# A change to a kernel

A Trainium2 kernel in Tile. Each change is traced through the code before it is run; then its result is given, and at the end why.

## The inputs

From the reference program:

~~~python
D_MODEL = 1024
BATCH = 1
SEQ = 256
DEPTH = 1
N_MIXERS = 4
NORM_EPS = 1e-6
NEG_INF = -1e30
F32 = jnp.float32
MOBA_HEADS = 16
MOBA_HEAD_DIM = D_MODEL // MOBA_HEADS
MOBA_BLOCK = 256
MOBA_TOPK = 3
MOBA_Q_CHUNK = 16
RWKV_HEAD_DIM = 64
RWKV_HEADS = D_MODEL // RWKV_HEAD_DIM
RWKV_DECAY_LORA = 64
RWKV_AAA_LORA = 64
RWKV_GATE_LORA = 160
RWKV_GN_EPS = 64e-5
RWKV_N_MIX = 6
SSD_D_INNER = 2 * D_MODEL
SSD_HEAD_DIM = 64
SSD_HEADS = SSD_D_INNER // SSD_HEAD_DIM
SSD_GROUPS = 4
SSD_STATE = 128
SSD_CONV = 4
SSD_CHUNK = 128
SSD_CONV_DIM = SSD_D_INNER + 2 * SSD_GROUPS * SSD_STATE
SSD_IN_DIM = SSD_D_INNER + SSD_CONV_DIM + SSD_HEADS
SSD_NORM_EPS = 1e-5
CONF_KERNEL = 31
CONF_LN_EPS = 1e-5
D_FF = 2816
FFN_CONV = 3
kernel_name = 'hybrid_moba_rwkv7_ssd_conformer'
~~~

The reference program's inputs, by name, type and shape:

~~~text
x: float32 [1, 256, 1024]
norm_mix: float32 [1, 1024]
norm_ffn: float32 [1, 1024]
norm_final: float32 [1024]
ffn_w_up: float32 [1, 1024, 5632]
ffn_conv_w: float32 [1, 3, 5632]
ffn_conv_b: float32 [1, 5632]
ffn_w_down: float32 [1, 2816, 1024]
moba_w_qkv: float32 [1, 1024, 3072]
moba_w_o: float32 [1, 1024, 1024]
rwkv_mu: float32 [0, 6, 1024]
rwkv_w_rkv: float32 [0, 3, 1024, 1024]
rwkv_w0: float32 [0, 1024]
rwkv_w1: float32 [0, 1024, 64]
rwkv_w2: float32 [0, 64, 1024]
rwkv_a0: float32 [0, 1024]
rwkv_a1: float32 [0, 1024, 64]
rwkv_a2: float32 [0, 64, 1024]
rwkv_g1: float32 [0, 1024, 160]
rwkv_g2: float32 [0, 160, 1024]
rwkv_k_k: float32 [0, 1024]
rwkv_k_a: float32 [0, 1024]
rwkv_r_k: float32 [0, 16, 64]
rwkv_gn_w: float32 [0, 1024]
rwkv_gn_b: float32 [0, 1024]
rwkv_w_o: float32 [0, 1024, 1024]
ssd_w_in: float32 [0, 1024, 5152]
ssd_conv_w: float32 [0, 4, 3072]
ssd_conv_b: float32 [0, 3072]
ssd_dt_bias: float32 [0, 32]
ssd_a_log: float32 [0, 32]
ssd_d: float32 [0, 32]
ssd_norm_w: float32 [0, 2048]
ssd_w_out: float32 [0, 2048, 1024]
conf_w_pw1: float32 [0, 1024, 2048]
conf_b_pw1: float32 [0, 2048]
conf_dw_w: float32 [0, 31, 1024]
conf_dw_b: float32 [0, 1024]
conf_ln_w: float32 [0, 1024]
conf_ln_b: float32 [0, 1024]
conf_w_pw2: float32 [0, 1024, 1024]
conf_b_pw2: float32 [0, 1024]
~~~

## The kernel

This version passes the check below.

~~~python
from contextlib import ExitStack
import concourse.bass as bass
import concourse.tile as tile
from concourse import mybir
from concourse._compat import with_exitstack
F32 = mybir.dt.float32
F32R = mybir.dt.float32r
BF16 = mybir.dt.bfloat16
AF = mybir.ActivationFunctionType
ALU = mybir.AluOpType
AX = mybir.AxisListType
P = 128
S = 256
D = 1024
KT = D // P
NP = 8
DFF = 2816
NC = DFF // P
EPS = 1e-6
NPRM = 16 + 4 * 44
NEG = -1e30
BIG = 3e38
QSCALE = 0.125
START = [
    "QH1", "HV0", "HV1", "QL1", "LV0", "SS0", "V0", "LV1", "SS1", "QH0", "RS", "V1", "HQ0", "BC", "V2", "KF0", "KF1",
    "KH0", "QL0", "KL0", "HQ1", "LQ0", "V3", "LQ1", "VH1", "VH0", "VL1", "VL0"
]
LAST = [
    "KH-", "Ha0", "W0", "QL-", "OL-", "Hb1", "KL-", "La0", "SC", "MX", "Hw30", "Lb1", "Ha1", "E0", "E1", "La1",
    "RC", "N1", "TR6", "TH6", "TL6", "W2", "W1", "Hb0", "Lw30", "N0", "PV6", "Hw50", "TR7", "W3", "Lb0", "Hw40",
    "Lw40", "TH7", "TL7", "OH6", "Hw60", "Lw50", "OL6", "PV7", "OH7", "OL7", "Hc0", "Hw70", "Lw60", "Lc0", "W4",
    "Lw70"
]
SCHED = [
    ("OL", 1), ("KH", 1), ("QL", 1), ("H0", 0), ("KL", 1), ("L0", 0), ("A", 0), ("TR", 0), ("H1", 0),
    ("SC", 0), ("TH", 0), ("MX", 0), ("E0", 0), ("E1", 0), ("TL", 0), ("RC", 0), ("QH", 0), ("L1", 0),
    ("N0", 0), ("B", 0), ("KF", 0), ("N1", 0), ("H2", 0), ("PV", 0), ("OH", 0), ("L2", 0)
]
@with_exitstack
def hybrid_layer(ctx: ExitStack, tc: tile.TileContext, a):
    nc = tc.nc
    pe, dve, act, pool = nc.tensor, nc.vector, nc.scalar, nc.gpsimd
    cst = ctx.enter_context(tc.tile_pool(name="cst", bufs=1))
    wp = ctx.enter_context(tc.tile_pool(name="wp", bufs=1))
    wk = ctx.enter_context(tc.tile_pool(name="wk", bufs=2))
    ps = ctx.enter_context(tc.tile_pool(name="ps", bufs=1, space=bass.MemoryType.PSUM))
    ctx.enter_context(tc.manual_schedule())
    def f32(t):
        return t.bitcast(F32)
    def psA():
        return ps.tile([P, 512], F32, name="psA", tag="A", bufs=4)
    def psS(i):
        return ps.tile([P, 512], F32, name=f"psS{i}", tag=f"S{i}")
    def psT():
        return ps.tile([P, 2, 512], F32, name="psT", tag="T")
    ones = cst.tile([P, P], F32, name="ones")
    pool.memset(ones, 1.0)
    ident = cst.tile([P, P], F32, name="ident")
    pool.affine_select(out=ident, in_=ones, pattern=[[-1, P]], compare_op=ALU.is_equal,
                       fill=0.0, base=0, channel_multiplier=1)
    mask = cst.tile([P, S], F32, name="mask")
    pool.memset(mask, 0.0)
    pool.affine_select(out=mask[:, P:S], in_=mask[:, P:S], pattern=[[-1, P]], compare_op=ALU.is_ge,
                       fill=NEG, base=0, channel_multiplier=1)
    neghalf = cst.tile([P, 2], F32, name="neghalf")
    pool.memset(neghalf, -0.5)
    pads = [[cst.tile([P, S + 2], F32, name=f"pad{i}{g}") for g in range(2)] for i in range(2)]
    for i in range(2):
        for g in range(2):
            pool.memset(pads[i][g][:, 0:2], 0.0)
    KMh = [cst.tile([P, 2, S], F32R, name=f"KMh{i}") for i in range(2)]
    KMl = [cst.tile([P, 2, S], F32R, name=f"KMl{i}") for i in range(2)]
    for i in range(2):
        for t in (KMh[i], KMl[i]):
            pool.memset(f32(t[64:P, 0, :]), 0.0)
            pool.memset(f32(t[0:64, 1, :]), 0.0)
    x_sb = cst.tile([P, 2, D], F32, name="x_sb")
    head = cst.tile([P, NPRM + 3 * KT * S], F32, name="head")
    prm = head[:, :NPRM]
    first = head[:, NPRM:].rearrange("p (i k s) -> p i k s", i=3, k=KT)
    XTr = first[:, 0]
    x1 = XTr.rearrange("p (t k) s -> p t (k s)", t=2)
    XT = cst.tile([P, KT, 2, S], F32R, name="XT")
    XTh, XTl = XT[:, :, 0, :], XT[:, :, 1, :]
    R = cst.tile([P, S], F32, name="R")
    st = cst.tile([P, 32], F32, name="st")
    nc.sync.dma_start(head[:, NPRM - 16:NPRM + S], a["head"][:, NPRM - 16:])
    nc.scalar.dma_start(first[:, 1, 0, :], a["first"][:, 0, 1, :])
    nc.sync.dma_start(first[:, 2, 0, :], a["first"][:, 0, 2, :])
    for k in range(1, KT):
        if k < 3:
            nc.sync.dma_start(first[:, 0:2, k, :], a["first"][:, k, 0:2])
            nc.sync.dma_start(first[:, 2, k, :], a["first"][:, k, 2])
        else:
            nc.sync.dma_start(first[:, :, k, :], a["first"][:, k])
    act.activation(st[:, 31:32], neghalf[:, 0:1], AF.Exp)
    wps = psA()
    warm = nc.const_aps.tensor(1.0, [P, 512], BF16)
    for i in range(8):
        pe.matmul(wps, warm[:, :P], warm, start=True, stop=True)
    flat = head[:, NPRM:].rearrange("p (i c) -> p i c", i=3)
    raws = [flat[:, 1], flat[:, 2]] + [wp.tile([P, 2048], F32, name=f"raw{i}") for i in range(2)]
    free = [2, 3]
    def hi2():
        return wp.tile([P, 2048], F32R, name="whi", tag="whi", bufs=2)
    def lo2():
        return wp.tile([P, 2048], F32R, name="wlo", tag="wlo", bufs=2)
    def raw1():
        return wp.tile([P, 1024], F32, name="rawd", tag="rawd", bufs=3)
    def hi1():
        return wp.tile([P, 1024], F32R, name="dhi", tag="dhi", bufs=3)
    def lo1():
        return wp.tile([P, 1024], F32R, name="dlo", tag="dlo", bufs=3)
    live = {2048: 0, 1024: 0}
    cap = {2048: 4, 1024: 3}
    pumping = [None]
    class Unit:
        def __init__(self, src, size, pieces):
            self.src, self.size, self.n, self.left, self.hi = src, size, pieces, pieces, None
        def load(self, pieces=1):
            if self.size == 2048:
                self.slot = free.pop(0)
            self.raw = raws[self.slot] if self.size == 2048 else raw1()
            live[self.size] += 1
            w = self.size // pieces
            for i in range(pieces):
                nc.sync.dma_start(self.raw[:, i * w:(i + 1) * w], self.src[:, i * w:(i + 1) * w])
            return self
        def alloc(self, hi=None, lo=None):
            if hi is not None:
                self.hi, self.lo = hi, lo
                return
            self.hi = hi2() if self.size == 2048 else hi1()
            self.lo = lo2() if self.size == 2048 else lo1()
        def sl(self, i):
            w = self.size // self.n
            return slice(i * w, (i + 1) * w)
        def hi_cols(self, c):
            act.activation(self.hi[:, c], self.raw[:, c], AF.Copy)
        def lo_cols(self, c):
            dve.tensor_sub(self.lo[:, c], self.raw[:, c], f32(self.hi[:, c]))
        def split_hi(self, i):
            if self.hi is None:
                self.alloc()
            self.hi_cols(self.sl(i))
        def split_lo(self, i):
            self.lo_cols(self.sl(i))
            self.left -= 1
            if not self.left:
                self.done()
        def done(self):
            if self.size == 2048:
                free.append(self.slot)
            live[self.size] -= 1
            if pumping[0]:
                pumping[0]()
        def split(self, i):
            self.split_hi(i)
            self.split_lo(i)
        def v(self, t, k):
            return t.rearrange("p (k c) -> p k c", k=k)
    QK = [Unit(a["wqk"][j - 2] if j > 1 else None, 2048, 2) for j in range(NP)]
    VW = [Unit(a["wv"][i], 2048, 2) for i in range(4)]
    WO = [Unit(a["wo"][j], 1024, 1) for j in range(NP)]
    UP = [Unit(a["wup"][c], 2048, 2) for c in range(NC)]
    DN = [Unit(a["wdn"][c], 1024, 1) for c in range(NC)]
    for j in range(2):
        QK[j].slot = j
        live[2048] += 1
    VW[0].load(2)
    nc.sync.dma_start(head[:, :NPRM - 16], a["head"][:, :NPRM - 16])
    VW[1].load(2)
    for t in range(2):
        nc.sync.dma_start(x_sb[:, t, :], a["x"][t * P:(t + 1) * P, :])
    cw = prm[:, 0:132].rearrange("p (j c) -> p j c", j=3)
    cb = prm[:, 132:176]
    g1 = prm[:, 176:184]
    g2 = prm[:, 184:192]
    def mm3(out, l, r, first, last):
        (lh, ll), (rh, rl) = l, r
        pe.matmul(out, lh, rh, start=first, stop=False)
        pe.matmul(out, lh, rl, start=False, stop=False)
        pe.matmul(out, ll, rh, start=False, stop=last)
    def gain_hi(k, src, g):
        act.activation(XTh[:, k, :], src, AF.Copy, scale=g[:, k:k + 1])
    def gain_lo(k, src, g):
        dve.scalar_tensor_tensor(XTl[:, k, :], src, g[:, k:k + 1], f32(XTh[:, k, :]),
                                 op0=ALU.mult, op1=ALU.subtract)
    def proj(out, unit, k, off):
        h, l = unit.v(unit.hi, KT), unit.v(unit.lo, KT)
        mm3(out[:, :S], (h[:, k, off:off + P], l[:, k, off:off + P]), (XTh[:, k, :], XTl[:, k, :]),
            k == 0, k == KT - 1)
    def ssq(src, col, junk):
        act.activation(junk, src, AF.Square, accum_out=st[:, col:col + 1])
    def rstd(cin, cout, n=1):
        dve.tensor_scalar(st[:, cin:cin + n], st[:, cin:cin + n], 1.0 / D, EPS, op0=ALU.mult, op1=ALU.add)
        pool.tensor_tensor(st[:, cout:cout + n], st[:, cin:cin + n], neghalf[:, :n], op=ALU.pow)
    def bcast_R(c, alloc):
        rp = alloc()
        for t in range(2):
            pe.transpose(rp[:, t * P:(t + 1) * P], st[:, c + t:c + t + 1].to_broadcast([P, P]), ident)
        act.activation(R, rp[:, :S], AF.Copy)
    Vh = wp.tile([P, 2, D], F32R, name="Vh")
    Vl = wp.tile([P, 2, D], F32R, name="Vl")
    OTh = wp.tile([P, NP, S], F32R, name="OTh")
    OTl = wp.tile([P, NP, S], F32R, name="OTl")
    qps, kps, SP, PR, PT, OP = {}, {}, {}, {}, {}, {}
    KF, QH, QL = {}, {}, {}
    rows = [slice(0, 64), slice(64, P)]
    def q_hi(j):
        QH[j] = wk.tile([P, S], F32R, name="QH", tag="mh", bufs=3)
        act.activation(QH[j], qps[j][:, :S], AF.Copy)
    def q_lo(j):
        QL[j] = wk.tile([P, S], F32R, name="QL", tag="ml", bufs=3)
        dve.tensor_sub(QL[j], qps[j][:, :S], f32(QH[j]))
    def k_evac(j):
        KF[j] = wk.tile([P, S], F32, name="KF", tag="QT")
        dve.tensor_mul(KF[j], kps[j][:, :S], R)
    def k_hi(j):
        for h in range(2):
            act.activation(KMh[j % 2][rows[h], h, :], KF[j][rows[h], :], AF.Copy)
    def k_lo(j):
        for h in range(2):
            dve.tensor_sub(KMl[j % 2][rows[h], h, :], KF[j][rows[h], :], f32(KMh[j % 2][rows[h], h, :]))
    def scores(j):
        kh, kl = KMh[j % 2], KMl[j % 2]
        SP[j] = []
        for t in range(2):
            q, n = slice(t * P, (t + 1) * P), (t + 1) * P
            SP[j].append(psS(t)[:, :2 * n].rearrange("p (h s) -> p h s", h=2))
            mm3(SP[j][t], (QH[j][:, q], QL[j][:, q]), (kh[:, :, :n], kl[:, :, :n]), True, True)
    mx, sm = {}, {}
    def softmax_dve(j):
        PR[j] = wk.tile([P, 2, 384], F32, name="PR")
        mx[j] = wk.tile([P, 4], F32, name="mx")
        for t in range(2):
            c = slice(0, P) if t == 0 else slice(P, P + S)
            for h in range(2):
                dve.tensor_tensor_reduce(PR[j][:, h, c], SP[j][t][:, h, :], mask[:, P:S] if t == 0 else mask,
                                         st[:, 4 + t:5 + t], BIG, ALU.add, ALU.min,
                                         mx[j][:, 2 * t + h:2 * t + h + 1])
    def softmax_exp(j, t):
        if t == 0:
            sm[j] = wk.tile([P, 8], F32, name="sm")
        c = slice(0, P) if t == 0 else slice(P, P + S)
        for h in range(2):
            i = 2 * t + h
            act.activation(PR[j][:, h, c], PR[j][:, h, c], AF.Exp, scale=-1.0,
                           bias=mx[j][:, i:i + 1], accum_out=sm[j][:, i:i + 1])
    def softmax_recip(j):
        dve.reciprocal(sm[j][:, 4:8], sm[j][:, 0:4])
    def softmax_norm(j, t):
        for h in range(2):
            r = sm[j][:, 4 + 2 * t + h:5 + 2 * t + h]
            if t == 0:
                act.activation(PR[j][:, h, 0:P], PR[j][:, h, 0:P], AF.Copy, scale=r)
            else:
                dve.tensor_scalar(PR[j][:, h, P:P + S], PR[j][:, h, P:P + S], r, None, op0=ALU.mult)
    def transp(j):
        PT[j] = psT()
        for h in range(2):
            for b in range(3):
                pe.transpose(PT[j][:, h, b * P:(b + 1) * P], PR[j][:, h, b * P:(b + 1) * P], ident)
    pth, ptl = {}, {}
    def pt_hi(j):
        pth[j] = wk.tile([P, 2, 384], F32R, name="pth", bufs=1)
        ptl[j] = wk.tile([P, 2, 384], F32R, name="ptl", bufs=1)
        act.activation(pth[j], PT[j][:, :, 0:384], AF.Copy)
    def pt_lo(j):
        dve.tensor_sub(ptl[j], PT[j][:, :, 0:384], f32(pth[j]))
    def pv(j, alloc=None):
        OP[j] = (alloc or psA)()
        o = OP[j].rearrange("p (h q) -> p h q", h=2)
        OP[j] = o
        c = slice(j * P, (j + 1) * P)
        mm3(o, (Vh[:, 0, c], Vl[:, 0, c]), (pth[j][:, :, 0:S], ptl[j][:, :, 0:S]), True, False)
        mm3(o[:, :, P:S], (Vh[:, 1, c], Vl[:, 1, c]), (pth[j][:, :, S:384], ptl[j][:, :, S:384]), False, True)
    def o_hi(j):
        for h in range(2):
            r = slice(64 * h, 64 * h + 64)
            act.activation(OTh[r, j, :], OP[j][r, h, :], AF.Copy)
    def o_lo(j):
        for h in range(2):
            r = slice(64 * h, 64 * h + 64)
            dve.tensor_sub(OTl[r, j, :], OP[j][r, h, :], f32(OTh[r, j, :]))
    def v_mm(half, part, vp, ts=(0, 1), kks=range(4)):
        u = VW[2 * half + part]
        h, l = u.v(u.hi, 4), u.v(u.lo, 4)
        for t in ts:
            for kk in kks:
                k = 4 * part + kk
                tk = slice(t * P, (t + 1) * P)
                mm3(vp[t], (XTh[:, k, tk], XTl[:, k, tk]), (h[:, kk, :], l[:, kk, :]), k == 0, k == KT - 1)
    def v_hi(half, vp, t):
        c = slice(half * 512, (half + 1) * 512)
        act.activation(Vh[:, t, c], vp[t], AF.Copy, scale=st[:, 2 + t:3 + t])
    def v_lo(half, vp, t):
        c = slice(half * 512, (half + 1) * 512)
        dve.scalar_tensor_tensor(Vl[:, t, c], vp[t], st[:, 2 + t:3 + t], f32(Vh[:, t, c]),
                                 op0=ALU.mult, op1=ALU.subtract)
    def qproj(j):
        qps[j] = psA()
        for k in range(KT):
            proj(qps[j], QK[j], k, 0)
    def kproj(j):
        kps[j] = psA()
        for k in range(KT):
            proj(kps[j], QK[j], k, P)
    for j in range(2):
        qps[j], kps[j] = psA(), psA()
        QK[j].alloc()
    for k in range(KT):
        c = slice(S * k, S * k + S)
        if k == 0:
            dve.tensor_scalar(XTh[:, k, :], XTr[:, k, :], g1[:, k:k + 1], None, op0=ALU.mult)
        else:
            gain_hi(k, XTr[:, k, :], g1)
        for j in range(2):
            act.activation(QK[j].hi[:, c], first[:, 1 + j, k, :], AF.Copy)
        gain_lo(k, XTr[:, k, :], g1)
        for j in range(2):
            dve.tensor_sub(QK[j].lo[:, c], first[:, 1 + j, k, :], f32(QK[j].hi[:, c]))
        outs = [(o[j], QK[j], off) for j in range(2) for o, off in ((qps, 0), (kps, P))]
        for some in ((outs[:2], outs[2:]) if k < 3 else (outs,)):
            for o, u, off in some:
                pe.matmul(o[:, :S], u.v(u.hi, KT)[:, k, off:off + P], XTh[:, k, :], start=k == 0, stop=False)
            for o, u, off in some:
                pe.matmul(o[:, :S], u.v(u.hi, KT)[:, k, off:off + P], XTl[:, k, :], start=False, stop=False)
            for o, u, off in some:
                pe.matmul(o[:, :S], u.v(u.lo, KT)[:, k, off:off + P], XTh[:, k, :], start=False, stop=k == KT - 1)
    QK[0].done()
    QK[1].done()
    VW[0].alloc(OTh.rearrange("p j s -> p (j s)"), OTl.rearrange("p j s -> p (j s)"))
    for i in range(2):
        VW[0].split(i)
    t01 = psT()
    vp = [t01[:, 0, :], t01[:, 1, :]]
    def halves(u, key):
        return {f"{n}{key}{i}": (lambda f=f, i=i: f(i)) for n, f in (("H", u.split_hi), ("L", u.split_lo)) for i in range(u.n)}
    def scales():
        rstd(0, 2, 2)
        dve.tensor_scalar(st[:, 4:6], st[:, 2:4], -QSCALE, None, op0=ALU.mult)
    start = {"V0": lambda: v_mm(0, 0, vp), "V1": lambda: v_mm(0, 1, vp, (0,), (0, 1)), "V2": lambda: v_mm(0, 1, vp, (0,), (2, 3)),
             "V3": lambda: v_mm(0, 1, vp, (1,)), "KH0": lambda: k_hi(0), "KL0": lambda: k_lo(0),
             "RS": scales, "BC": lambda: bcast_R(2, lambda: psS(0)), **halves(VW[1], "V"), **halves(QK[2], "Q")}
    for i in range(2):
        start |= {f"QH{i}": lambda i=i: q_hi(i), f"QL{i}": lambda i=i: q_lo(i), f"KF{i}": lambda i=i: k_evac(i),
                  f"SS{i}": lambda i=i: ssq(x_sb[:, i, :], i, x1[:, i, :]),
                  f"VH{i}": lambda i=i: v_hi(0, vp, i), f"VL{i}": lambda i=i: v_lo(0, vp, i)}
    QK[2].load(2)
    for name in START:
        start[name]()
    order = [QK[3], QK[4], QK[5], VW[2], VW[3], QK[6], QK[7]] + WO[:3] + UP[:3] + WO[3:] + [UP[3], DN[0]]
    for c in range(4, NC):
        order += [UP[c], DN[c - 3]]
    order += DN[NC - 3:]
    def pump():
        while order and live[order[0].size] < cap[order[0].size]:
            order.pop(0).load()
    pumping[0] = pump
    pump()
    def steps(a_mm, b_mm, j, s_j, t_j, nxt):
        nxt = [(u, i) for u in nxt for i in range(u.n)]
        d = {"A": a_mm, "B": b_mm, "SC": lambda: scores(s_j), "MX": lambda: softmax_dve(s_j),
             "E0": lambda: softmax_exp(s_j, 0), "E1": lambda: softmax_exp(s_j, 1),
             "RC": lambda: softmax_recip(s_j), "N0": lambda: softmax_norm(s_j, 0), "N1": lambda: softmax_norm(s_j, 1),
             "KH": lambda: k_hi(s_j + 1), "KL": lambda: k_lo(s_j + 1)}
        for n, (u, i) in enumerate(nxt):
            d[f"H{n}"], d[f"L{n}"] = (lambda u=u, i=i: u.split_hi(i)), (lambda u=u, i=i: u.split_lo(i))
        if j is not None:
            d |= {"QH": lambda: q_hi(j), "QL": lambda: q_lo(j), "KF": lambda: k_evac(j)}
        if t_j is not None:
            d |= {"TR": lambda: transp(t_j), "TH": lambda: pt_hi(t_j), "TL": lambda: pt_lo(t_j), "PV": lambda: pv(t_j),
                  "OH": lambda: o_hi(t_j), "OL": lambda: o_lo(t_j)}
        return d
    ticks = [{}]
    def tick(*args):
        ticks.append(steps(*args))
        for name, lag in SCHED:
            ticks[-1 - lag].get(name, lambda: None)()
    def qk_tick(j, *args):
        tick(lambda: qproj(j), lambda: kproj(j), j, *args)
    qk_tick(2, 0, None, [QK[3]])
    qk_tick(3, 1, 0, [QK[4]])
    qk_tick(4, 2, 1, [QK[5]])
    qk_tick(5, 3, 2, [VW[2]])
    vp = [psA(), psA()]
    def v1_b():
        v_mm(1, 1, vp)
        for t in range(2):
            v_hi(1, vp, t)
            v_lo(1, vp, t)
    for i in range(2):
        VW[3].split(i)
    tick(lambda: v_mm(1, 0, vp), v1_b, None, 4, 3, [QK[6]])
    qk_tick(6, 5, 4, [QK[7], WO[0]])
    qk_tick(7, 6, 5, [WO[1], WO[2]])
    acc = {}
    for h in range(2):
        for t in range(2):
            acc[t, h] = psA()
    def wo_mm(j, t, half):
        ts = slice(t * P, (t + 1) * P)
        hs = slice(half * 512, (half + 1) * 512)
        mm3(acc[t, half], (OTh[:, j, ts], OTl[:, j, ts]), (WO[j].hi[:, hs], WO[j].lo[:, hs]), j == 0, j == NP - 1)
    def wo_all(j):
        for half in range(2):
            for t in range(2):
                wo_mm(j, t, half)
    def flat2(t):
        return t.rearrange("p a b -> p (a b)")
    def up_alloc(c):
        if c % 4 == 2:
            UP[c].alloc(flat2(Vh), flat2(Vl))
        elif c % 4 == 3:
            UP[c].alloc(flat2(OTh), flat2(OTl))
    def up2():
        up_alloc(2)
        UP[2].split_hi(0)
    last = {f"{k}-": f for k, f in ticks[-1].items()}
    for u, key in [(UP[0], "a"), (UP[1], "b")] + [(WO[i], f"w{i}") for i in range(3, NP)]:
        last |= halves(u, key)
    for i in range(5):
        last[f"W{i}"] = lambda i=i: wo_all(i)
    last |= {"SC": lambda: scores(7), "MX": lambda: softmax_dve(7), "E0": lambda: softmax_exp(7, 0),
             "E1": lambda: softmax_exp(7, 1), "RC": lambda: softmax_recip(7), "N0": lambda: softmax_norm(7, 0),
             "N1": lambda: softmax_norm(7, 1), "Hc0": up2, "Lc0": lambda: UP[2].split_lo(0)}
    for i in (6, 7):
        last |= {f"TR{i}": lambda i=i: transp(i), f"TH{i}": lambda i=i: pt_hi(i), f"TL{i}": lambda i=i: pt_lo(i),
                 f"PV{i}": lambda i=i: pv(i, lambda: psS(i - 6)), f"OH{i}": lambda i=i: o_hi(i), f"OL{i}": lambda i=i: o_lo(i)}
    for name in LAST:
        last[name]()
    gps = {}
    t01 = psT()
    xt = [[t01[:, 0, :], t01[:, 1, :]], [psS(0), psS(1)]]
    def residual(t, half):
        hs = slice(half * 512, (half + 1) * 512)
        dve.tensor_add(x1[:, t, hs], acc[t, half], x_sb[:, t, hs])
    def xtr(half, t):
        v = [b.rearrange("p (k s) -> p k s", k=2) for b in xt[half]]
        for k in range(4):
            pe.transpose(v[k // 2][:, k % 2, t * P:(t + 1) * P], x1[:, t, (4 * half + k) * P:(4 * half + k + 1) * P], ident)
    def xsplit(half, ks):
        v = [b.rearrange("p (k s) -> p k s", k=2) for b in xt[half]]
        for k in ks:
            gain_hi(4 * half + k, v[k // 2][:, k % 2, :], g2)
        for k in ks:
            gain_lo(4 * half + k, v[k // 2][:, k % 2, :], g2)
    def wide(c):
        return 3 <= c < NC - 1
    def up(c, g, ks):
        if (c, g) not in gps:
            gps[c, g] = psA()
        for k in ks:
            if not wide(c):
                proj(gps[c, g], UP[c], k, g * P)
                continue
            h, l = (UP[c].v(t, KT)[:, k, g * P:(g + 1) * P] for t in (UP[c].hi, UP[c].lo))
            pe.matmul(gps[c, g], h, XT[:, k], start=k == 0, stop=False)
            pe.matmul(gps[c, g][:, :S], l, XTh[:, k, :], start=False, stop=k == KT - 1)
    for t in range(2):
        wo_mm(5, t, 0)
        wo_mm(6, t, 0)
    for t in range(2):
        wo_mm(7, t, 0)
        residual(t, 0)
    wo_mm(5, 0, 1)
    xtr(0, 0)
    wo_mm(6, 0, 1)
    xtr(0, 1)
    wo_mm(7, 0, 1)
    xsplit(0, (0, 1))
    residual(0, 1)
    xsplit(0, (2, 3))
    UP[2].split_hi(1)
    ssq(x1[:, 0, :], 8, x_sb[:, 0, :])
    for j in (5, 6, 7):
        wo_mm(j, 1, 1)
    residual(1, 1)
    UP[2].split_lo(1)
    xtr(1, 0)
    up(0, 0, range(4))
    xtr(1, 1)
    up(0, 1, range(4))
    up(1, 0, range(4))
    xsplit(1, (0, 1))
    xsplit(1, (2, 3))
    ssq(x1[:, 1, :], 9, x_sb[:, 1, :])
    rstd(8, 10, 2)
    for k in range(4, KT):
        up(0, 0, (k,))
        up(0, 1, (k,))
    bcast_R(10, lambda: psT()[:, 0, :])
    up(1, 0, range(4, KT))
    up(1, 1, range(KT))
    gF = [wk.tile([P, 512], F32, name=f"gF{i}", tag="PR") for i in range(2)]
    for i in range(2):
        nc.scalar.dma_start(gF[i], bass.AP(tensor=a["gF"].tensor, offset=a["gF"].offset + 512 * i, ap=[[0, P], [1, 512]]))
    def fold():
        for i in range(2):
            act.activation(gF[i], gF[i], AF.Copy, scale=32.0)
    y = {}
    mh, ml = {}, {}
    def scale_r(c, g):
        u, v = pads[c % 2][g][:, 2:S + 2], gps[c, g]
        if wide(c):
            act.activation(u, v[:, S:], AF.Copy)
            dve.tensor_add(u, v[:, :S], u)
            dve.tensor_mul(u, u, R)
        else:
            dve.tensor_mul(u, v[:, :S], R)
    def center(c, g):
        y[c, g] = wk.tile([P, S], F32, name=f"y{g}", tag=f"y{g}")
        act.activation(y[c, g], pads[c % 2][g][:, 2:S + 2], AF.Identity, scale=cw[:, 2, g * NC + c:g * NC + c + 1],
                       bias=cb[:, g * NC + c:g * NC + c + 1])
    def conv(c, g, j):
        col = g * NC + c
        dve.scalar_tensor_tensor(y[c, g], pads[c % 2][g][:, j:j + S], cw[:, j, col:col + 1], y[c, g],
                                 op0=ALU.mult, op1=ALU.add)
    def down(c, t, lo, hi):
        ts = slice(t * P, (t + 1) * P)
        mm3(da[t][lo // 512], (mh[c][:, ts], ml[c][:, ts]), (DN[c].hi[:, lo:hi], DN[c].lo[:, lo:hi]),
            c == 0, c == (NC - 4 if t and lo else NC - 1))
    def down_t(c, t):
        down(c, t, 0, 512)
        down(c, t, 512, D)
    def last_chain(c):
        sact = wk.tile([P, S], F32, name="sact", tag="QT")
        act.activation(sact, y[c, 0], AF.Silu)
        m = wk.tile([P, S], F32, name="m", tag="KT")
        y[c, 1] = wk.tile([P, S], F32, name="y1", tag="y1")
        mh[c] = wk.tile([P, S], F32R, name="mh", tag="mh", bufs=3)
        ml[c] = wk.tile([P, S], F32R, name="ml", tag="ml", bufs=3)
        pad, col = pads[c % 2][1], NC + c
        dve.tensor_mul(pad[:, 2:S + 2], gps[c, 1][:, :S], R)
        w, bias = cw[:, 2, col:col + 1], cb[:, col:col + 1]
        dve.tensor_scalar(y[c, 1][:, :P], pad[:, 2:2 + P], w, bias, op0=ALU.mult, op1=ALU.add)
        act.activation(y[c, 1][:, P:], pad[:, 2 + P:2 + S], AF.Identity, scale=w, bias=bias)
        for t in range(2):
            s, at = slice(t * P, (t + 1) * P), lambda j: slice(t * P + j, (t + 1) * P + j)
            for j in (1, 0):
                dve.scalar_tensor_tensor(y[c, 1][:, s], pad[:, at(j)], cw[:, j, col:col + 1], y[c, 1][:, s],
                                         op0=ALU.mult, op1=ALU.add)
            dve.tensor_mul(m[:, s], sact[:, s], y[c, 1][:, s])
            dve.tensor_copy(mh[c][:, s], m[:, s])
            dve.tensor_sub(ml[c][:, s], m[:, s], f32(mh[c][:, s]))
    for c in range(NC):
        lone, nu = c == NC - 1, UP[c + 3] if c + 3 < NC else None
        if c > 1:
            up(c, 0, range(KT))
        if c == 5:
            fold()
        if not lone:
            DN[c].split_hi(0)
        else:
            scale_r(c, 0)
            center(c, 0)
            DN[c].split_lo(0)
            conv(c, 0, 1)
            conv(c, 0, 0)
        if c > 1:
            up(c, 1, range(KT))
        if lone:
            last_chain(c)
            continue
        scale_r(c, 0)
        scale_r(c, 1)
        center(c, 0)
        center(c, 1)
        if nu:
            up_alloc(c + 3)
            nu.split_hi(0)
        if 0 < c < NC - 1:
            DN[c].split_lo(0)
        for j in (1, 0):
            conv(c, 0, j)
            conv(c, 1, j)
        sact = wk.tile([P, S], F32, name="sact", tag="QT")
        act.activation(sact, y[c, 0], AF.Silu)
        if nu:
            nu.split_hi(1)
            nu.split_lo(0)
        m = wk.tile([P, S], F32, name="m", tag="KT")
        dve.tensor_mul(m, sact, y[c, 1])
        mh[c] = wk.tile([P, S], F32R, name="mh", tag="mh", bufs=3)
        ml[c] = wk.tile([P, S], F32R, name="ml", tag="ml", bufs=3)
        act.activation(mh[c], m, AF.Copy)
        if nu:
            nu.split_lo(1)
        dve.tensor_sub(ml[c], m, f32(mh[c]))
        if c == 0:
            DN[c].split_lo(0)
        if c == NC - 2:
            DN[c + 1].alloc(hi2()[:, :D], lo2()[:, :D])
            DN[c + 1].split_hi(0)
        if c == 2:
            t01 = psT()
            da = [[t01[:, 0, :], t01[:, 1, :]], [psS(0), psS(1)]]
        if 2 <= c < NC - 1:
            for t in range(2):
                down_t(c - 2, t)
    c0, c1, c2 = NC - 3, NC - 2, NC - 1
    junk = XT.rearrange("p k i s -> p (k i s)")
    halves = [slice(0, 512), slice(512, D)]
    def last_add(t, hs, src):
        dve.tensor_add(x1[:, t, hs], src, x1[:, t, hs])
    def last_ssq(t, hs, col):
        act.activation(junk[:, hs], x1[:, t, hs], AF.Square, accum_out=st[:, col:col + 1])
    def gains(t, half, eng=dve):
        eng.tensor_mul(x_sb[:, t, halves[half]], x1[:, t, halves[half]], gF[half])
    def scaled(t, hs):
        act.activation(x_sb[:, t, hs], x_sb[:, t, hs], AF.Copy, scale=st[:, 14 + t:15 + t])
    def rsqrt(t, col):
        pool.tensor_tensor(st[:, 14 + t:15 + t], st[:, col:col + 1], neghalf[:, :1], op=ALU.pow)
    def out(eng, t, hs):
        eng.dma_start(a["out"][t * P:(t + 1) * P, hs], x_sb[:, t, hs])
    down_t(c0, 0)
    down_t(c1, 0)
    for h in range(2):
        pe.matmul(da[0][h], mh[c2][:, :P], DN[c2].hi[:, halves[h]], start=False, stop=False)
        pe.matmul(da[0][h], mh[c2][:, :P], DN[c2].lo[:, halves[h]], start=False, stop=False)
        pe.matmul(da[0][h], ml[c2][:, :P], DN[c2].hi[:, halves[h]], start=False, stop=True)
    for h in range(2):
        last_add(0, halves[h], da[0][h])
        last_ssq(0, halves[h], 16 + h)
        if h == 0:
            gains(0, 0, pool)
    q = [slice(512, 768), slice(768, D)]
    last_add(1, halves[1], da[1][1])
    own = [psA(), psA()]
    def down_own(i):
        for c in (c0, c1, c2):
            mm3(own[i][:, :256], (mh[c][:, P:], ml[c][:, P:]), (DN[c].hi[:, q[i]], DN[c].lo[:, q[i]]), c == c0, c == c2)
    dve.tensor_scalar(st[:, 20:21], st[:, 16:17], st[:, 17:18], D * EPS, op0=ALU.add, op1=ALU.add)
    rsqrt(0, 20)
    for c in (c0, c1, c2):
        down(c, 1, 0, 512)
    last_add(1, halves[0], da[1][0])
    last_ssq(1, halves[0], 18)
    down_own(0)
    last_add(1, q[0], own[0][:, :256])
    last_ssq(1, q[0], 19)
    gains(0, 1)
    down_own(1)
    last_add(1, q[1], own[1][:, :256])
    dve.tensor_scalar(st[:, 21:22], st[:, 18:19], st[:, 19:20], D * EPS, op0=ALU.add, op1=ALU.add)
    dve.tensor_tensor_reduce(R, x1[:, 1, q[1]], x1[:, 1, q[1]], 1.0, st[:, 21:22], ALU.mult, ALU.add, st[:, 22:23])
    rsqrt(1, 22)
    for h in range(2):
        scaled(0, halves[h])
        out(nc.sync, 0, halves[h])
    gains(1, 0)
    gains(1, 1)
    scaled(1, slice(0, 384))
    out(nc.scalar, 1, slice(0, 384))
    dve.tensor_scalar(x_sb[:, 1, 384:], x_sb[:, 1, 384:], st[:, 15:16], None, op0=ALU.mult)
    out(nc.sync, 1, slice(384, D))
def kernel(**inputs):
    import numpy as np
    import concourse.bacc as bacc
    from concourse.bass_utils import run_bass_kernel_spmd
    def rows(w, cols):
        n = w.shape[1] // cols
        return w.reshape(KT, P, n, cols).transpose(2, 1, 0, 3)
    x = np.asarray(inputs["x"])[0]
    wqkv = np.asarray(inputs["moba_w_qkv"])[0]
    wup = np.asarray(inputs["ffn_w_up"])[0]
    prm = np.concatenate([
        np.asarray(inputs["ffn_conv_w"])[0].reshape(3 * 2 * NC, P), np.asarray(inputs["ffn_conv_b"])[0].reshape(2 * NC, P),
        np.asarray(inputs["norm_mix"])[0].reshape(KT, P), np.asarray(inputs["norm_ffn"])[0].reshape(KT, P)], axis=0).T
    xT = x.T.reshape(KT, P, S).transpose(1, 0, 2).reshape(P, KT * S)
    wqk = np.concatenate([rows(wqkv[:, :D], P), rows(wqkv[:, D:2 * D], P)], axis=3)
    arrays = {
        "x": x,
        "head": np.concatenate([prm, xT[:, :S]], axis=1),
        "first": np.stack([xT.reshape(P, KT, S), wqk[0], wqk[1]], axis=2),
        "wqk": wqk[2:].reshape(NP - 2, P, 2048),
        "wv": wqkv[:, 2 * D:].reshape(2, 4, P, 2, 512).transpose(3, 0, 2, 1, 4).reshape(4, P, 2048),
        "wo": np.asarray(inputs["moba_w_o"])[0].reshape(NP, P, D),
        "wup": np.concatenate([rows(wup[:, :DFF], P), rows(wup[:, DFF:], P)], axis=3).reshape(NC, P, 2048),
        "wdn": np.asarray(inputs["ffn_w_down"])[0].reshape(NC, P, D),
        "gF": np.asarray(inputs["norm_final"]),
    }
    arrays = {f"in_{k}": np.ascontiguousarray(v) for k, v in arrays.items()}
    nc = bacc.Bacc("TRN2", target_bir_lowering=False, num_devices=1)
    aps = {k[3:]: nc.dram_tensor(k, v.shape, mybir.dt.from_np(v.dtype), kind="ExternalInput").ap()
           for k, v in arrays.items()}
    aps["out"] = nc.dram_tensor("out", (S, D), F32, kind="ExternalOutput").ap()
    with tile.TileContext(nc) as tc:
        hybrid_layer(tc, aps)
    r = run_bass_kernel_spmd(nc, [arrays], core_ids=[0])
    return r.results[0]["out"].reshape(1, S, D)
~~~

## The check

Each version is built for the chip and then run in the instruction-level simulator with its race detector on. The run must end, and the outputs must be finite and agree with the reference within bounds. A version can fail by a data race, a semaphore race, a deadlock, NaN or inf, wrong values, a read of memory that it has not written, or a refusal by the build. The simulator fills memory that was never written with NaN and refuses most reads of bytes that still belong to an earlier tile. Tile gives a tile its slot at its first write; tiles of one tag take their slots in the order in which the code first writes them, while other ready work may be reordered; a deadlock over slots is found when the kernel is built.

## Change 1, to the kernel above

~~~diff
--- before.py
+++ after.py
@@ -527,6 +527,7 @@
     def last_chain(c):
         sact = wk.tile([P, S], F32, name="sact", tag="QT")
         act.activation(sact, y[c, 0], AF.Silu)
+        act.activation(st[:, 31:32], st[:, 16:17], AF.Sqrt, scale=0.0)
         m = wk.tile([P, S], F32, name="m", tag="KT")
         y[c, 1] = wk.tile([P, S], F32, name="y1", tag="y1")
         mh[c] = wk.tile([P, S], F32R, name="mh", tag="mh", bufs=3)
@@ -623,8 +624,7 @@
     for h in range(2):
         last_add(0, halves[h], da[0][h])
         last_ssq(0, halves[h], 16 + h)
-        if h == 0:
-            gains(0, 0, pool)
+        gains(0, h, pool)
     q = [slice(512, 768), slice(768, D)]
     last_add(1, halves[1], da[1][1])
     own = [psA(), psA()]
@@ -640,17 +640,17 @@
     down_own(0)
     last_add(1, q[0], own[0][:, :256])
     last_ssq(1, q[0], 19)
-    gains(0, 1)
+    gains(1, 0)
     down_own(1)
     last_add(1, q[1], own[1][:, :256])
     dve.tensor_scalar(st[:, 21:22], st[:, 18:19], st[:, 19:20], D * EPS, op0=ALU.add, op1=ALU.add)
     dve.tensor_tensor_reduce(R, x1[:, 1, q[1]], x1[:, 1, q[1]], 1.0, st[:, 21:22], ALU.mult, ALU.add, st[:, 22:23])
-    rsqrt(1, 22)
     for h in range(2):
         scaled(0, halves[h])
         out(nc.sync, 0, halves[h])
-    gains(1, 0)
+    act.activation(st[:, 23:24], st[:, 22:23], AF.Sqrt)
     gains(1, 1)
+    dve.reciprocal(st[:, 15:16], st[:, 23:24])
     scaled(1, slice(0, 384))
     out(nc.scalar, 1, slice(0, 384))
     dve.tensor_scalar(x_sb[:, 1, 384:], x_sb[:, 1, 384:], st[:, 15:16], None, op0=ALU.mult)
~~~

### Trace

1. The hunks in order.
 - `last_chain`: one new ACT instruction reads `st[:, 16:17]` with `scale=0.0`, applies `AF.Sqrt` and writes `st[:, 31:32]`.
 - h loop of the tail: `gains(0, h, pool)` now runs for h = 0 and 1, so `x_sb[:, 0, 512:1024]` moves from DVE to GpSimd.
 - After the `st[:, 19:20]` sum: `gains(0, 1)` becomes `gains(1, 0)`.
 - `rsqrt(1, 22)` is removed. An ACT Sqrt goes from `st[:, 22:23]` to `st[:, 23:24]`, and a DVE `reciprocal` goes into `st[:, 15:16]`.
 - No pool tag, PSUM bank or explicit semaphore is touched.

2. Second hunk: are the operands of `gains(0, 1, pool)` legal and ready? The line is `eng.tensor_mul(x_sb[:, t, halves[half]], x1[:, t, halves[half]], gF[half])`. All three operands are SBUF tiles: `x_sb` and `head` (which `x1` views) come from `cst`, and `gF` comes from `wk`. The Trainium skill's PSUM page bars GpSimd from PSUM only, so the engine is legal. `last_add(0, halves[1], da[0][1])` writes x1 just before, and `gF[1]` was scaled by `fold()` at c = 5. The later reader is `scaled(0, halves[1])`, and Tile tracks this DVE/GpSimd/ACT dependency across the tiles. Closed by `last_add(0, halves[h], da[0][h])`.

3. Third hunk: does `gains(1, 0)` read x1 too early? It needs `x1[:, 1, 0:512]`, which is written by `last_add(1, halves[0], da[1][0])`, several lines above. It writes `x_sb[:, 1, 0:512]`. The last earlier use of that range was as junk for `ssq(x1[:, 1, :], 9, x_sb[:, 1, :])`, long before. `residual(1, ...)` had read the original x even earlier. Each of the four gains is still issued exactly once: (0,0), (0,1), (1,0), (1,1). Closed.

4. Fourth hunk: do the values agree? Column 21 holds st18 + st19 + D·EPS. The `tensor_tensor_reduce` starts from it, adds the squares of the last 256 columns and leaves the result in column 22. The old value was column 22 to the power −0.5; the new one is 1/sqrt(column 22). These are the same quantity, and `gF` carries the factor 32 = sqrt(1024). Column 23 is written by Sqrt before `reciprocal` reads it, and column 15 is written before `scaled(1, slice(0, 384))` and the DVE `tensor_scalar` read it. The skill's measured Sqrt error is 58 ULP on [1,2), which is small for an output scale. Row tile 0 keeps `rsqrt(0, 20)` into column 14. Closed by `dve.reciprocal(st[:, 15:16], st[:, 23:24])`.

5. First hunk: who writes `st[:, 16:17]` before `last_chain` runs? `st` is `cst.tile([P, 32], F32, name="st")`, with bufs=1 and no memset. Writers in program order:
 - column 31 by the early Exp;
 - columns 0 and 1 by `ssq(x_sb[:, i, :], i, ...)`;
 - columns 2 and 3 by `rstd(0, 2, 2)`, then 4 and 5 by `dve.tensor_scalar(st[:, 4:6], ...)`;
 - columns 8 and 9 by `ssq`, then 10 and 11 by `rstd(8, 10, 2)`.

 Column 16 gets its first write at `last_ssq(0, halves[0], 16)`, in the tail.

6. Trips of the c loop: c = 0 and c = 10 never call `last_chain`; c = 21 does, since `lone` is `c == NC - 1` and NC = 22. The tail's `last_ssq` comes after that loop. Could the read be moved behind the write? The read is recorded first, so the later write of column 16 is a write after read and must follow it. Both instructions are also on ACT, and the kernel's `tc.manual_schedule()` keeps each engine's instructions in the order written.

7. Does `scale=0.0` make the content harmless? ACTIVATE computes func(scale · in + bias), and the operand is still fetched. The fill is NaN, and 0 · NaN is NaN, so Sqrt yields NaN in column 31. Nothing reads column 31 later, so the output would not carry it. The read of unwritten bytes stands regardless. The early warm-up avoided this by reading `neghalf[:, 0:1]`, which has a memset.

8. Weighing: steps 2 to 4 show the real arithmetic is sound. Step 5 gives a fault that is certain on every schedule: 128 partitions of column 16 are read before any write. The NaN in scratch column 31 is a consequence of that same read, so it ranks second as a name for it. The forecast is a failure at the table-preloading Sqrt, as a read of memory never written.

Verdict before the run: it reads memory that it has not written, or goes out of bounds (chance of passing: 7 in 100).

### Result

The version read memory that it had not written, or went out of bounds.

~~~text
RuntimeError: Attempt to read data for sbuf tensor st_104 (id: 22) accessed memory that's uninitialized
~~~

## Trying a fix

Step 5 found this fault. The message's `sbuf tensor st_104 (id: 22)` is the tile `st`; the message names no column, but column 16 is the one that the preload in `last_chain` reads early. The repair must give that Sqrt a written source, and `ones` has its memset.

~~~diff
--- before.py
+++ after.py
@@ -528,5 +528,5 @@
         sact = wk.tile([P, S], F32, name="sact", tag="QT")
         act.activation(sact, y[c, 0], AF.Silu)
-        act.activation(st[:, 31:32], st[:, 16:17], AF.Sqrt, scale=0.0)
+        act.activation(st[:, 31:32], ones[:, 0:1], AF.Sqrt, scale=0.0)
         m = wk.tile([P, S], F32, name="m", tag="KT")
         y[c, 1] = wk.tile([P, S], F32, name="y1", tag="y1")
~~~

The preload now computes the square root of 0 from `ones`, which `pool.memset(ones, 1.0)` fills on all 128 partitions and nothing overwrites. Column 31 is scratch. Columns 22 and 23 are both written before they are read, and all four gains are still issued. The remaining risk is a second fault in the reordered tail, such as an accuracy bound on Sqrt or a dependency around the GpSimd gain, and both look small. Chance of passing: 91 in 100.

The patched version passed the check.

The pass confirms that the refused reader was this Sqrt, since the patch changes that line alone. The patch cures the read and keeps the preload, its place and its `scale=0.0`; no part of the change is given up. `neghalf[:, 0:1]`, which the early Exp reads, would also be a written source. The changed tail passed only as a whole, so no hunk of it is proven alone, and the patched version was not run on a chip.

## Why change 1 failed

The rule comes from the check: bytes must be written before they are read. `scale=0.0` gave this float32 read no exemption; the Trainium skill's ScalarE table page computes fma(x, scale, bias) per element. Before the change no line read this column ahead of its write; the early Exp reads the memset `neghalf`.

On a chip no output would suffer, by the code: column 31 holds only this dead result and the early Exp's, and nothing reads it. Only the checker objects; a chip is not run.

The trace in hindsight. The forecast before the first run was right. Step 5 decided it, by listing the writers of `st` and finding column 16's first in the tail; step 6 placed the read at c = 21, before that write.

Steps 1 and 4 miscount the hunks: the diff prints three, and what step 4 calls the fourth is the later part of the third.

Two steps lean on more than the evidence. Step 4 applies 58 ULP, measured on [1,2), to column 22, a sum built from 1024 squares that need not lie there; the patched version keeps this Sqrt and reciprocal, which settles the check's bounds and not the chip's accuracy. Step 7's "Sqrt yields NaN" is a guess: a NaN input gets the special result that the function's own table holds, no table for Sqrt is printed here, and the run stopped at the read.

The pass also bears out the conclusions of steps 2 and 3, as far as the check reaches.

To carry over. Check that all bytes that an added or moved instruction reads, a dummy activation's input included, already have a writer earlier in program order. For an activation on a float32 input, neither a zero scale nor a discarded result excuses the read in this check.
